# A change to a kernel

A Trainium2 kernel in raw Bass. Each change is traced through the code before it is run; then its result is given, and at the end why.

## The inputs

From the reference program:

~~~python
D_MODEL = 2048
BATCH = 1
SEQ = 256
DEPTH = 1
MLA_HEADS = 8
QK_NOPE = 128
QK_ROPE = 64
V_HEAD = 128
Q_LORA = 512
KV_LORA = 512
ROPE_THETA = 10000.0
SWA_Q_HEADS = 16
SWA_KV_HEADS = 2
SWA_GROUP = SWA_Q_HEADS // SWA_KV_HEADS
SWA_HEAD_DIM = 64
WINDOW = 128
BLOCK = 128
REL_BUCKETS = 32
REL_MAX_DIST = 128
MLP_HIDDEN = 4 * D_MODEL
EPS = 1e-6
MLA_WIDTH = MLA_HEADS * V_HEAD
SWA_WIDTH = SWA_Q_HEADS * SWA_HEAD_DIM
MIX_WIDTH = MLA_WIDTH + SWA_WIDTH
SWA_KV_WIDTH = SWA_KV_HEADS * SWA_HEAD_DIM
IN_WIDTH = Q_LORA + KV_LORA + QK_ROPE + SWA_WIDTH + 2 * SWA_KV_WIDTH
IN_SPLIT_POINTS = (
    Q_LORA,
    Q_LORA + KV_LORA,
    Q_LORA + KV_LORA + QK_ROPE,
    Q_LORA + KV_LORA + QK_ROPE + SWA_WIDTH,
    Q_LORA + KV_LORA + QK_ROPE + SWA_WIDTH + SWA_KV_WIDTH,
)
SGU_WIDTH = D_MODEL // 2
SGU_CHUNK = 128
SGU_GROUPS = 8
SGU_GROUP_DIM = SGU_WIDTH // SGU_GROUPS
HY_WIDTH = D_MODEL // 2
HY_ORDER = 2
HY_SHORT = 3
HY_EMB = 33
HY_BANDS = (HY_EMB - 1) // 2
def setup_inputs(seed=0):
    out = dict(first_inputs(seed))
    for name, value in second_inputs(seed + 1).items():
        if name != "x":
            out[name + "_2"] = value
    return out
def setup_inputs(seed=0):
    import zlib
    import numpy as np
    out = dict(_drawn_inputs(seed))
    spreads = {}
    factors = {'attn_norm': 3.325,
     'q_a_norm': 8.0,
     'kv_a_norm': 6.016,
     'sinks': 8.0,
     'b_ada_2': 8.0,
     'b_in_2': 8.0,
     'sgu_ln_g_2': 192.368,
     'sgu_ln_b_2': 200.0,
     'sgu_b_2': 200.0,
     'hy_conv_w_2': 2.876,
     'hy_conv_b_2': 8.0,
     'hy_w1_2': 7.767,
     'hy_b1_2': 8.0,
     'hy_w2_2': 6.526,
     'hy_b2_2': 8.0,
     'hy_freq_2': 8.0,
     'hy_w3_2': 5.813,
     'hy_skip_2': 2.994,
     'w_branch_b_2': 2.927,
     'b_o_2': 200.0,
     'ln1_b_2': 2.831,
     'b_m1_2': 8.0,
     'b_m2_2': 8.0,
     'ln2_b_2': 2.749,
     'sgu_w_2': 3.071}
    for name, (base, spread) in spreads.items():
        noise = np.random.default_rng([zlib.crc32(name.encode()), seed]).standard_normal(out[name].shape)
        drawn = base * np.exp(spread * noise) if base else spread * noise
        out[name] = __import__('jax').numpy.asarray(drawn.astype(out[name].dtype))
    for name, factor in factors.items():
        out[name] = (out[name] * factor).astype(out[name].dtype)
    return out
~~~

## The kernel

This version passes the check below. Parts that the changes do not touch are left out, as marked.

~~~python
import math
from contextlib import ExitStack
import concourse.bass as bass
import numpy as np
from concourse import mybir
F32 = mybir.dt.float32
F32R = mybir.dt.float32r
I32 = mybir.dt.int32
BF16 = mybir.dt.bfloat16
ALU = mybir.AluOpType
ACT = mybir.ActivationFunctionType
AX = mybir.AxisListType
P = 128
D = 2048
S = 256
NB = S // P
DC = D // P
Q_LORA = 512
KV_LORA = 512
# ... lines 20 to 22 left out
HALF = ROPE // 2
# ... lines 24 to 27 left out
EPS = 1e-6
# ... lines 29 to 38 left out
T_IN, T_KR, T_QB, T_KVB, T_WOUT = 0, 18, 19, 22, 26
T_MLP1 = 42
T_Z = 170
T_BA, T_BB, T_WO, T_MLP2 = 242, 250, 258, 274
SWA_0, MLA_0 = 9, T_WOUT
N_TILES = 402
U_IN, U_QB, U_KVB, U_WOUT, U_MLP1, U_Z = 0, 10, 16, 24, 32, 80
U_BA, U_BB, U_WO, U_MLP2, U_END = 116, 124, 132, 136, 184
QT, QU = 32, 12
UPT, UPU = 16, 8
N_ADA = 96
WOUT_ORDER = [(n, k) for n in range(4) for k in range(2)] + [(0, 2), (1, 2), (0, 3), (1, 3), (2, 2), (2, 3), (3, 2), (3, 3)]
def stream_order():
    order, a = [("w", w) for w in range(T_MLP1 + 2)], 0
    for step in range(T_MLP1, T_BA):
# ... lines 54 to 62 stand in the diff
            order.append(("a", a))
            a += 1
    assert a == N_ADA
    return order + [("w", w) for w in range(T_BA + 2, N_TILES)]
ORDER = stream_order()
WHERE = {what: n for n, what in enumerate(ORDER)}
def place(w):
    return WHERE["w", w]
def job(w):
    if w == T_KR:
        return "narrow", U_IN + 9, 0
    if w < T_QB:
        return "feat", U_IN + w // 2, 8 * (w % 2)
    if w < T_WOUT:
        return "pair", U_QB + 2 * (w - T_QB), 0
# ... lines 78 to 80 left out
    if T_Z <= w < T_BA:
        l = (0, 2, 1, 3)[w - T_Z] if w < T_Z + 4 else w - T_Z
        return "feat", U_Z + l // 2, 8 * (l % 2)
    if T_BA <= w < T_BB:
        return "column", U_BA + w - T_BA, 0
    if T_BB <= w < T_WO:
        return "half", U_BA + w - T_BA, 0
    if T_WO <= w < T_MLP2:
        return "tok", U_WO + (w - T_WO) // 4, 4 * ((w - T_WO) % 4)
    t0, u0 = (T_MLP1, U_MLP1) if w < T_Z else (T_MLP2, U_MLP2)
# ... lines 91 to 93 left out
    if l < UPT:
        return "up", u0 + QU * q + l // 2, 8 * (l % 2)
    return "tok", u0 + QU * q + UPU + (l - UPT) // 4, 4 * (l % 4)
# ... lines 97 to 99 left out
def ends(w):
    kind, u, k0 = job(w)
    if T_WOUT <= w < T_MLP1:
        return k0 in (4, 12)
    return kind in ("column", "half", "pair", "narrow") or k0 == (12 if kind == "tok" else 8)
def columns_of(w):
    return TILE // 2 if w == T_KR else TILE
# ... lines 107 to 127 left out
def _program(nc, dram, out, ctx):
    names = {}
    def sem(name):
        if name not in names:
            names[name] = ctx.enter_context(nc.semaphore(name))
        return names[name]
    A0 = -(-nc.sbuf_base // 64) * 64
    ctx.enter_context(nc.sbuf_tensor("arena", [P, 53200], F32))
    def at(name, shape, dt, off):
        return nc.alloc_sbuf_tensor_at(name, shape, dt, offset=A0 + off)
    K = 1024
# ... lines 139 to 148 left out
    Z = 144 * K
# ... lines 150 to 172 left out
    F0 = 64 * K
    c_q = at("c_q", [P, LC, 2 * S], F32R, F0)
    c_kv = at("c_kv", [P, LC, 2 * S], F32R, F0 + 8 * K)
    c_raw = at("c_raw", [P, 2 * LC, S], F32, F0 + 16 * K)
    steps = at("steps", [P, 2, 16, P], BF16, F0 + 24 * K)
    v_tok = at("v_tok", [P, NB, NH * P], F32, F0 + 24 * K)
    sqf = at("sqf", [P, 4, S], F32, Z + 50 * K)
    aside = at("aside", [P, 2, D], F32, F0)
    kr_raw = at("kr_raw", [ROPE, S], F32, F0 + 16 * K)
    rep = at("rep", [ROPE, 2, P], F32, Z + 48 * K + 512)
    diag = at("diag", [P, NB, P], F32, F0 + 16 * K)
    bias = at("bias", [P, SWH, 3 * P], F32, Z)
    q_nope = at("q_nope", [P, NH, S], F32, Z)
    k_nope = at("k_nope", [P, NH, S], F32, Z + 8 * K)
    v_feat = at("v_feat", [P, NH, S], F32, Z + 16 * K)
    q_swa = at("q_swa", [P, NPAIR, S], F32, Z + 24 * K)
    q_rope = at("q_rope", [P, 4, S], F32, Z + 24 * K)
    rope_tmp = at("rope_tmp", [P, 4, S], F32, Z + 28 * K)
    k_swa = at("k_swa", [P, S], F32, Z + 32 * K)
    v_swa = at("v_swa", [P, S], F32, Z + 33 * K)
    k_rope = at("k_rope", [P, 2, S], F32, Z + 34 * K)
    cos = at("cos", [P, S], F32, Z + 36 * K)
    sin = at("sin", [P, S], F32, Z + 37 * K)
    tev = at("tev", [P, 2, 2, S], F32, Z + 50 * K)
    r_x = at("r_x", [P, S], F32, Z + 38 * K)
    r_q = at("r_q", [P, S], F32, Z + 39 * K)
    r_kv = at("r_kv", [P, S], F32, Z + 40 * K)
    vs_tok = at("vs_tok", [P, NB, P], F32, Z + 41 * K)
    prob_a = at("prob_a", [P, 2, 3 * P], F32, Z + 42 * K)
    prob_b = at("prob_b", [P, 2, 3 * P], F32, F0 + 28 * K)
    prob_t = at("prob_t", [P, 6, P], F32, Z + 45 * K)
    st = at("st", [P, 32], F32, Z + 48 * K)
    pos_i = at("pos_i", [P, S], I32, Z + 42 * K)
# ... lines 206 to 271 left out
    evac_done = sem("evac_done")
    ada_mac = sem("ada_mac")
    def acc(u):
        b = 2 * (u % 2)
        return ps[:, b:b + 2, 0:S]
    def summed(e, u, w):
        if T_QB <= w < T_WOUT and u % 2 == 0:
            e.wait_ge(sem("half_done"), w - T_QB + 1)
        else:
            e.wait_ge(tile_done, w + 1)
# ... lines 282 to 324 left out
    def _(pool):
# ... lines 326 to 329 left out
        pool.dma_start(ident[:], dram["ident"]).then_inc(sem("consts_loaded"), 16)
        pool.dma_start(mask[:], dram["window"]).then_inc(sem("consts_loaded"), 16)
        pool.dma_start(rep[:], dram["rep"]).then_inc(sem("consts_loaded"), 16)
        pool.memset(mod[:], 0.0).then_inc(sem("mod_cleared"), 1)
        pool.wait_ge(sem("bias_taken"), 6)
# ... lines 335 to 355 left out
        pool.wait_ge(tile_done, T_Z)
# ... lines 357 to 370 left out
        pool.wait_ge(evac_done, U_MLP2)
# ... lines 372 to 375 left out
    def _(pe):
        def weights_moved(w, rhs, k0, nj, u, off, first, last, ready):
            for j in range(nj):
# ... lines 379 to 381 left out
                for c in range(2):
                    a = off + (j * 2 + c) * P
                    o2 = acc(u)[:, c]
# ... lines 385 to 389 left out
        def narrow(w, rhs, u):
            for k in range(DC):
                o2 = acc(u)[0:ROPE, 0]
# ... lines 393 to 438 left out
        def tile(w, rhs, ready=None, hook=None):
# ... lines 440 to 449 left out
            elif kind == "tok":
                if ready is not None:
                    pe.wait_ge(*ready(k0 // 4))
                mm = tokens_moved(w, rhs, k0, u, first, ends(w))
            elif kind == "narrow":
                mm = narrow(w, rhs, u)
            elif kind == "column":
                mm = column_by_column(w, rhs, u)
            elif kind == "up":
                mm = both_halves(w, rhs, k0, 8, u, first, ends(w), ready, hook)
            else:
                if hook is not None:
                    weights_moved(w, rhs, k0, 4, u, 0, first, False, ready)
                    hook()
                    mm = weights_moved(w, rhs, k0 + 4, 4, u, 1024, False, ends(w), ready)
                else:
                    mm = weights_moved(w, rhs, k0, 8, u, 0, first, ends(w), ready)
# ... lines 467 to 472 left out
        def c_sums(i):
            pe.wait_ge(sem("c_squared"), i + 1)
            pe.wait_ge(sem("scores_taken"), NPAIR)
            stats(sqf, 4, True, True, bank=4 + i).then_inc(sem("c_summed"), 1)
# ... lines 477 to 488 left out
        def swa_scores(b):
            for h in range(2):
                a = slice(64 * h, 64 * h + 64)
                for c0, qb, n in ((0, 0, P), (P, 1, S)):
                    mm = pe.matmul(ps[:, 4 + h, c0:c0 + n], q_swa[a, b, qb * P:qb * P + P],
                                   k_swa[a, 0:n], start=True, stop=True)
            return mm
        def head_scores(h):
# ... lines 497 to 500 left out
            for c0, qb, n in ((0, 0, P), (P, 1, S)):
# ... lines 502 to 504 left out
                pe.matmul(o2, q_rope[a, 2 * s, qc], k_rope[a, 0, 0:n], start=False, stop=False)
                mm = pe.matmul(o2, q_rope[a, 2 * s + 1, qc], k_rope[a, 1, 0:n], start=False, stop=True)
# ... lines 507 to 536 left out
                mm = pe.matmul(o2[:, P:S], vs_tok[:, 1, a], prob_t[:, 3 * h + 2, :], start=False, stop=True)
            return mm
        def attend(b):
            if b:
                pe.wait_ge(sem("probs_t_ready"), 2 * b)
                swa_values(b - 1).then_inc(sem("values_ready"), 1)
            if b + 1 < NPAIR:
                pe.wait_ge(sem("scores_taken"), b + 1)
                swa_scores(b + 1).then_inc(sem("scores_ready"), 1)
            if b < NPAIR:
                pe.wait_ge(sem("probs_ready"), b + 1)
                if b:
                    pe.wait_ge(sem("attn_out"), b)
# ... lines 550 to 558 stand in the diff
            if 1 <= w <= 6:
                ch = w - 1
# ... lines 561 to 569 stand in the diff
                    for i in range(3):
                        mm = pe.matmul(o2, steps[:, ch % 2, k, :], rel_part[:, i, :], start=(i == 0), stop=(i == 2))
                mm.then_inc(sem("bias_summed"), 1)
            if w == T_QB - 2:
                c_sums(0)
            if w == SWA_0 - 1:
                pe.wait_ge(evac_done, U_IN + 2)
                pe.wait_ge(sem("bias_taken"), 6)
                for j in range(NB):
# ... lines 579 to 584 stand in the diff
                    pe.wait_ge(sem("vs_taken"), 1)
                if b + 1 < NPAIR:
                    pe.wait_ge(evac_done, U_IN + 2 + (b + 1) // 2)
                attend(b)
        for w in range(T_QB, T_WOUT):
            if w == T_QB:
                pe.wait_ge(sem("cq_split"), 1)
            if w == T_KVB:
# ... lines 593 to 599 stand in the diff
                for c in range(2):
                    mm = pe.matmul(ps[:, 7, c * S:c * S + S], rep[:, c, :], kr_raw[:], start=True, stop=True)
                mm.then_inc(sem("kr_spread"), 1)
            if w in (MLA_0 - 3, MLA_0 - 2):
                j = w - (MLA_0 - 3)
                pe.wait_ge(evac_done, U_QB + 8 + 2 * j)
                if j == 0:
                    pe.wait_ge(sem("kr_taken"), 1)
                else:
                    pe.wait_ge(sem("v_taken"), 1)
                for h in range(4):
                    for t in range(NB):
                        mm = pe.transpose(ps[:, 6 + t, h * P:h * P + P], v_feat[:, 4 * j + h, t * P:t * P + P], ident[:])
                mm.then_inc(sem("v_turned"), 1)
            if w == MLA_0 - 1:
                pe.wait_ge(sem("rope_done"), 2)
                pe.wait_ge(sem("c_taken"), 2)
                pe.wait_ge(sem("v_taken"), 2)
                pe.wait_ge(evac_done, U_QB + 12)
                head_scores(0)
                head_scores(1)
        def m_turn(n):
            pe.wait_ge(evac_done, U_MLP1 - 4 + n + 1)
# ... lines 623 to 625 left out
        for w in range(T_WOUT, T_MLP1):
            i = w - T_WOUT
            if i == 0:
                pe.wait_ge(sem("swa_split"), 1)
# ... lines 630 to 668 left out
        def mlp(t0, u0, rhs_ready, hook=None, after=None):
            for w in range(t0, t0 + 4 * QT):
                q, l = divmod(w - t0, QT)
                if l < UPT:
                    if t0 == T_MLP2 and w == t0 + 1:
# ... lines 674 to 677 left out
                elif l < UPT + 4:
                    tile(w, hs, lambda g: (evac_done, u0 + QU * q + 2 * (g + 1)))
# ... lines 680 to 683 left out
                if t0 == T_MLP2 and w == T_MLP2 + 8:
# ... lines 685 to 697 left out
        for w in range(T_Z, T_BA):
            if w == T_Z + 1:
                pe.wait_ge(sem("f_lo"), 3)
            tile(w, xs, (lambda g: (sem("f_lo"), g + 1)) if w < T_Z + 4 else None,
                 (lambda: turn_normed("f", 3)) if w == T_Z else None)
            if w == T_Z + 9:
                pe.wait_ge(evac_done, U_Z + 4)
                stats(z_v, SGUC, True, True).then_inc(sem("v_meaned"), 1)
            if w == T_Z + 13:
# ... lines 707 to 709 left out
            if w in (T_Z + 16, T_Z + 18):
                j = (w - T_Z - 16) // 2
# ... lines 712 to 719 left out
            if w == T_Z + 20:
# ... lines 721 to 728 left out
        def turn_input(i):
# ... lines 730 to 734 left out
            else:
                pe.wait_ge(evac_done, U_Z + 26 + 2 * half)
# ... lines 737 to 767 left out
        for half in range(2):
            pe.wait_ge(sem("yb_split"), half + 1)
            for w in range(T_BB, T_BB + 2):
# ... lines 771 to 777 left out
        for w in range(T_BB + 2, T_WO):
            tile(w, y_b)
            if w == T_BB + 4:
                pe.wait_ge(sem("g1_diags"), 1)
                rows().then_inc(sem("g1_spread"), 1)
        for w in range(T_WO, T_MLP2):
            tile(w, mixs, (lambda g: (evac_done, U_BB + 2 * (g + 1))) if w < T_WO + 4 else None)
        for n in range(3):
            turn_normed("ln1", n)
        mlp(T_MLP2, U_MLP2, lambda g: (sem("ln1_lo"), g + 1), hook=lambda: turn_normed("ln1", 3))
        pe.wait_ge(evac_done, U_END)
# ... lines 789 to 795 left out
    def _(act):
        def split(w):
            n = place(w)
            act.wait_ge(loaded[n % RING], 16 * (n // RING + 1))
            if w >= HIGH:
                act.wait_ge(tile_done, w - HIGH + 1)
            m = columns_of(w)
            act.activation(w_hi[:, w % HIGH, 0:m], stage[:, n % RING, 0:m], ACT.Copy).then_inc(hi_ready, 1)
        def square_block(n, u_end, last=False):
            if not last:
                act.wait_ge(evac_done, u_end - 4 + n + 1)
            if n or u_end == U_Z:
                act.wait_ge(sem("block_squared"), n + (0 if u_end == U_MLP1 else 4))
            for t in range(NB):
                if last:
                    act.wait_ge(*((sem("first_half_added"), 1) if t == 0 else (evac_done, u_end)))
# ... lines 812 to 814 left out
        def root():
            roots[0] += 1
            act.wait_ge(sem("var_ready"), roots[0])
            act.activation(vb[:], va[:], ACT.Sqrt).then_inc(sem("root_ready"), 1)
# ... lines 819 to 852 left out
        split(0)
        act.wait_ge(sem("cols_loaded"), 16)
        for g in range(4):
# ... lines 856 to 859 left out
            if g == 1:
                split(1)
# ... lines 862 to 877 left out
        def latent(i):
            act.wait_ge(evac_done, U_IN + 7 + 2 * i)
            if i:
                act.wait_ge(sem("c_summed"), 1)
            act.activation(sqf[:], c_raw[:, 4 * i:4 * i + 4, :], ACT.Square).then_inc(sem("c_squared"), 1)
            for c in range(LC):
                act.activation((c_q, c_kv)[i][:, c, 0:S], c_raw[:, 4 * i + c, :], ACT.Copy,
                               scale=col(("q_a_norm", "kv_a_norm")[i], c)).then_inc(sem("c_hi"), 1)
        def swa_out(b):
            act.wait_ge(sem("values_ready"), b + 1)
            act.activation(q_swa[:, b, :], ps[:, 6, 0:S], ACT.Copy).then_inc(sem("attn_out"), 1)
        for w in range(T_IN, T_QB):
# ... lines 890 to 900 stand in the diff
                split(3)
                act.wait_ge(sem("tokens_loaded"), 16 * NB)
                for t in range(NB):
                    act.activation(aside[:, t], resid[:, t, :], ACT.Square, accum_out=sums[:, t, 0:1]).then_inc(
                        sem("x_squared"), 1)
                token_root()
            if w == 8:
                for i, t in enumerate((sin, cos)):
                    act.wait_ge(sem("angle_ready"), i + 1)
                    act.activation(t[:], t[:], ACT.Sin).then_inc(sem("angle_done"), 1)
            if w == SWA_0 - 1:
                act.wait_ge(sem("vs_turned"), 1)
                act.activation(vs_tok[:], ps[:, 7, 0:S].rearrange("p (a b) -> p a b", b=P), ACT.Copy).then_inc(
                    sem("vs_taken"), 1)
            if w == T_KR - 4:
                latent(0)
            if w == T_KR:
                root()
                latent(1)
        act.wait_ge(tile_done, T_QB)
        act.wait_ge(sem("attn_out"), NPAIR)
# ... lines 922 to 929 stand in the diff
            if w in (MLA_0 - 3, MLA_0 - 2):
                j = w - (MLA_0 - 3)
                act.wait_ge(sem("v_turned"), j + 1)
                act.activation(v_tok[:, :, 4 * j * P:4 * (j + 1) * P], ps[:, 6:8, :], ACT.Copy).then_inc(
                    sem("v_taken"), 1)
        def head_exp(h):
            act.wait_ge(sem("head_max"), h + 1)
            prob = prob_a[:, h % 2]
            for j, a in ((0, slice(0, P)), (1, slice(P, 3 * P))):
                act.activation(prob[:, a], prob[:, a], ACT.Exp, bias=st[:, 10 + j:11 + j],
                               accum_out=st[:, 14 + j:15 + j]).then_inc(sem("head_exp"), 1)
        def head_take_turned(h):
# ... lines 942 to 955 left out
        for w in range(T_WOUT, T_MLP1):
            i = w - T_WOUT
            split(w + 2)
# ... lines 959 to 968 left out
            if i == 13:
                act.wait_ge(sem("c_loaded"), 16)
                act.activation(cond[:], c_row[:], ACT.Sigmoid).then_inc(sem("cond_gate"), 1)
        def take_up(u, w):
            i = up_count(u)
            b = 2 * (u % 2)
            act.wait_ge(tile_done, w + 1)
            act.wait_ge(evac_done, u if i % UPU == 0 else u - 1)
            if i == 0:
                act.wait_ge(sem("block_squared"), 4)
            act.activation(tev[:, u % 2], ps[:, b:b + 2, S:2 * S], ACT.Copy).then_inc(cross_ready, 1)
            j = i % UPU
# ... lines 981 to 988 stand in the diff
            a = w - T_MLP1
            if a in (11, 16):
                act.wait_ge(sem("hid_arg"), 1 if a == 11 else 2)
                act.activation(hid[:], hid_a[:], ACT.Sin).then_inc(sem("hid_sin"), 1)
            if a == 14:
                act.wait_ge(sem("delta_loaded"), 16)
                for j in range(NB):
                    act.activation(win[:, :, j, :], delta[:], ACT.Exp, scale=col("negt", j)).then_inc(
                        sem("win_ready"), 1)
            for i in range(4):
                if w == filter_tile(i) + 6:
                    act.wait_ge(sem("spectrum_made"), i + 1)
                    if i:
                        act.wait_ge(sem("spectrum_stored"), 16 * i)
                    act.activation(k_made[:], ps[:, 4:8, :], ACT.Copy).then_inc(sem("spectrum_taken"), 1)
            kind, u, _ = job(w)
            if kind == "up" and ends(w):
                take_up(u, w)
            n = u - U_Z + 4
            if n > 0 and job(w - 1)[1] == u - 1:
                square_block(n - 1, U_Z)
        act.activation(root_[:], r_two[:], ACT.Sqrt)
# ... lines 1011 to 1017 stand in the diff
            kind, u, _ = job(w)
            i = u - U_Z
            if w == T_Z + 12:
                act.wait_ge(sem("v_centered"), 1)
                for g in range(2):
                    act.activation(sq[:, g], z_v[:, 4 * g:4 * g + 4, :], ACT.Square).then_inc(sem("v_squared"), 1)
            if ends(w):
                summed(act, u, w)
                if i < 4:
                    dst, fn = z_v[:, 2 * i:2 * i + 2, :], ACT.Gelu
                elif i < 8:
                    dst, fn = z_u[:, 2 * i - 8:2 * i - 6, :], ACT.Gelu
                elif i < 16:
                    dst, fn = mixacc[:, 2 * i - 16:2 * i - 14, :], ACT.Sigmoid
                elif i < 24:
                    dst, fn = gate_b[:, 2 * i - 32:2 * i - 30, :], ACT.Sigmoid
                else:
                    act.wait_ge(evac_done, u - 1)
                    dst, fn = tev[:, u % 2], ACT.Identity
                for c in range(2):
                    ins = act.activation(dst[:, c, :], acc(u)[:, c], fn, bias=col("b_in", 2 * i + c))
                ins.then_inc(psum_free[u % 2], 1)
                act.wait_ge(psum_free[u % 2], u // 2 + 1)
                act.nop().then_inc(evac_done if i < 24 else sem("z_ready"), 1)
            if w == T_Z + 14:
                root()
            if w in (T_Z + 16, T_Z + 18):
                j = (w - T_Z - 16) // 2
# ... lines 1046 to 1048 left out
            if w == T_Z + 27:
# ... lines 1050 to 1055 left out
            act.activation(u_tok[:], ps[:, 4:6, :], ACT.Copy).then_inc(sem("u_ready"), 1)
        def take_yb(half):
            act.wait_ge(sem("conv_out"), 3 + half)
            act.wait_ge(sem("u_spectrum"), 4)
            act.activation(y_b[:, 4 * half:4 * half + 4, 0:S], z_h[:, 4 * half:4 * half + 4, :],
                           ACT.Copy).then_inc(sem("yb_hi"), 1)
        for w in range(T_BA, T_BB):
            if (w - T_BA) % 2 == 0 and w > T_BA:
                split(w + 2)
                take_input((w - T_BA) // 2)
            elif w == T_BA:
                take_input(0)
# ... lines 1068 to 1078 stand in the diff
            act.activation(mixs[:, c:c + 2, 0:S], tev[:, u % 2], ACT.Copy).then_inc(sem("mix_hi"), 1)
            if w == T_BB + 5:
# ... lines 1081 to 1091 stand in the diff
            kind, u, _ = job(w)
            if kind == "up" and ends(w):
                take_up(u, w)
            if w == T_MLP2 + 9:
                act.wait_ge(sem("g2_spread"), 1)
                act.activation(g2_row[:].rearrange("p (b c) -> p b c", b=4), ps[:, 4:8, :], ACT.Copy).then_inc(
                    sem("g2_ready"), 1)
        token_root()
        act.wait_ge(sem("ln2_scaled"), 1)
        scale_block("ln2", 2)
        scale_block("ln2", 3)
        for n in range(4):
# ... lines 1104 to 1115 left out
    def _(dve):
# ... lines 1117 to 1121 left out
        tt, ts, stt = dve.tensor_tensor, dve.tensor_scalar, dve.scalar_tensor_tensor
        def split(w):
            slot = place(w) % RING
            dve.wait_ge(hi_ready, w + 1)
            m = columns_of(w)
            tt(w_lo[:, slot, 0:m], stage[:, slot, 0:m], f(w_hi[:, w % HIGH, 0:m]), ALU.subtract).then_inc(lo_ready, 1)
        def rsqrt(bank, n, eps, dst, k):
            link(ts(va[:], ps[:, bank, 0:S], 1.0 / n, eps, ALU.mult, ALU.add))
            dve.nop().then_inc(sem("var_ready"), 1)
            dve.wait_ge(sem("root_ready"), k)
            link(dve.reciprocal(vb[:], vb[:]))
            link(tt(vc[:], vb[:], vb[:], ALU.mult))
            link(tt(vc[:], vc[:], va[:], ALU.mult))
            link(ts(vc[:], vc[:], -0.5, 1.5, ALU.mult, ALU.add))
            link(tt(dst, vb[:], vc[:], ALU.mult))
        roots = [0]
        def token_rsqrt(src, n, eps):
            link(ts(var[:], src, 1.0 / n, eps, ALU.mult, ALU.add))
            dve.nop().then_inc(sem("token_var_ready"), 1)
# ... lines 1141 to 1152 left out
        def took_done(ins, u):
            took(ins, u)
            dve.nop().then_inc(evac_done, 1)
        split(0)
        dve.wait_ge(sem("cols_loaded"), 16)
        for i in range(DC):
# ... lines 1159 to 1165 left out
            if i == 7:
                split(1)
# ... lines 1168 to 1221 left out
        def chunk_steps(ch):
            part, half = divmod(ch, 2)
            qb, kb = ((0, 0), (1, 0), (1, 1))[part]
            pq = pos_f[:, qb * P:qb * P + P].unsqueeze(1).broadcast_to([P, 16, P])
            a = (kb * 2 + half) * 16
            pk = posk_f[:, a:a + 16].unsqueeze(2).broadcast_to([P, 16, P])
            if ch >= 2:
                dve.wait_ge(sem("bias_summed"), ch - 1)
            stt(steps[:, ch % 2], pq, col("thr"), pk, ALU.subtract, ALU.is_ge).then_inc(sem("steps_ready"), 1)
        def take_bias(ch):
            dve.wait_ge(sem("bias_summed"), ch + 1)
            src = ps[:, 4 + 2 * (ch % 2):6 + 2 * (ch % 2), :].rearrange("p b (k g h) -> p h g (b k)", k=8, g=4)
            a = slice(ch * 64, ch * 64 + 64)
            tt(bias[:, :, a].rearrange("p h (g k) -> p h g k", g=4), src,
               mask[:, a].rearrange("p (g k) -> p g k", g=4).unsqueeze(1).broadcast_to([P, SWH, 4, 16]),
               ALU.add).then_inc(sem("bias_taken"), 1)
        positions()
        for w in range(T_IN, T_QB):
# ... lines 1240 to 1251 stand in the diff
                tt(diag[:], ident[:].unsqueeze(1).broadcast_to([P, NB, P]),
# ... lines 1253 to 1271 stand in the diff
                    took_done(tt(dst, t, over(r_x, 2), ALU.mult), u)
            if 1 <= w <= 6:
                take_bias(w - 1)
            if w == 7:
                angles()
            if w == T_KR - 4:
                latent(0)
            if w == T_KR - 1:
                dve.wait_ge(sem("c_summed"), 1)
                rsqrt(4, Q_LORA, EPS, r_q[:], 1)
        latent(1)
        def rope(x1, x2, signal):
            tt(rope_tmp[:, 0, :], x1, cos[:], ALU.mult)
            tt(rope_tmp[:, 1, :], x2, sin[:], ALU.mult)
            tt(rope_tmp[:, 2, :], x2, cos[:], ALU.mult)
            link(tt(rope_tmp[:, 3, :], x1, sin[:], ALU.mult))
            tt(x1, rope_tmp[:, 0, :], rope_tmp[:, 1, :], ALU.subtract)
            link(tt(x2, rope_tmp[:, 2, :], rope_tmp[:, 3, :], ALU.add))
            if signal is not None:
# ... lines 1291 to 1296 stand in the diff
                t = acc(u)
                i = u - U_QB
                if i < 4:
                    dst = q_nope[:, 2 * i:2 * i + 2, :]
                elif i < 6:
                    dst = q_rope[:, 2 * i - 8:2 * i - 6, :]
                elif i < 10:
                    dst = v_feat[:, 2 * i - 12:2 * i - 10, :]
# ... lines 1305 to 1324 stand in the diff
        def head_max(h):
            dve.wait_ge(sem("head_scored"), h + 1)
            if h >= 2:
                dve.wait_ge(sem("head_turned"), h - 1)
            prob = prob_a[:, h % 2]
            stt(prob, ps[:, 4 + h % 2, 0:3 * P], MLA_SCALE, mask[:], ALU.mult, ALU.add).then_inc(
                sem("head_scores_taken"), 1)
            dve.wait_ge(sem("head_scores_taken"), h + 1)
            dve.tensor_reduce(st[:, 6:7], prob[:, 0:P], AX.X, ALU.max)
            link(dve.tensor_reduce(st[:, 7:8], prob[:, P:3 * P], AX.X, ALU.max))
            ts(st[:, 10:12], st[:, 6:8], -1.0, None, ALU.mult).then_inc(sem("head_max"), 1)
        def head_norm(h):
# ... lines 1337 to 1354 left out
        for w in range(T_WOUT, T_MLP1):
# ... lines 1356 to 1358 left out
            split(w + 2)
# ... lines 1360 to 1365 left out
            if i == 14:
# ... lines 1367 to 1369 left out
                dve.nop().then_inc(sem("cond_made"), 1)
            _, u, _ = job(w)
            if ends(w):
                summed(dve, u, w)
# ... lines 1374 to 1376 left out
                took_done(ins, u)
        def condition(w):
            n = place(w) + 1
            kind, a = ORDER[n]
            if kind == "a":
                dve.wait_ge(loaded[n % RING], 16 * (n // RING + 1))
                src = stage[:, n % RING, :]
                stt(src, src, 1.0, cond[:], ALU.mult, ALU.mult, accum_out=mod[:, a:a + 1]).then_inc(ada_mac, 1)
        def take_up(u, second):
            i = up_count(u)
            j = i % UPU
            t = tev[:, u % 2]
            dve.wait_ge(cross_ready, i + 1)
            main = ps[:, 2 * (u % 2):2 * (u % 2) + 2, 0:S]
            if second:
                k = 2 * i - 2 * 4 * UPU
                stt(t[:, 0], main[:, 0], col("b_m1", k), t[:, 0], ALU.add, ALU.add)
                took(stt(t[:, 1], main[:, 1], col("b_m1", k + 1), t[:, 1], ALU.add, ALU.add), u)
            else:
                took(tt(t, main, t, ALU.add), u)
            stt(t, t, 0.0, t, ALU.max, ALU.mult).then_inc(squared, 1)
            dve.wait_ge(act_hi, i + 1)
# ... lines 1399 to 1407 stand in the diff
                dve.wait_ge(sem("block_squared"), 4)
                link(dve.tensor_reduce(sum_[:], sums[:], AX.X, ALU.add))
                link(ts(var[:], sum_[:], 1.0 / D, EPS, ALU.mult, ALU.add))
                link(dve.reciprocal(r_two[:], var[:]))
            a = w - T_MLP1
            if a in (9, 13):
                i = 0 if a == 9 else 1
                dve.wait_ge(sem("hid_pre"), i + 1)
                link(ts(hid_b[:], ps[0:64, 4, 0:S], col(("hb1", "hb2")[i], 0, 1, 64), col("freq", 0, 1, 64), ALU.add,
                        ALU.mult))
                turn_back(hid_a[:], hid_b[:], hid_n[:], 0.0, sem("hid_arg"))
            for i in range(4):
# ... lines 1420 to 1430 left out
            if w == T_Z - 6:
# ... lines 1432 to 1436 left out
            if not ends(w):
# ... lines 1438 to 1440 left out
            else:
                n = (u - U_MLP1) % QU - UPU
                summed(dve, u, w)
                for t in range(NB):
                    a = resid[:, t, block(n)]
                    ins = stt(a, ps[:, 2 * (u % 2) + t, :], r_two[:, t:t + 1], a, ALU.mult, ALU.add)
                    if w == T_Z - 1 and t == 0:
                        ins.then_inc(sem("first_half_added"), 1)
                took_done(ins, u)
# ... lines 1450 to 1472 left out
            normed(name, 0)
            normed(name, 1)
            normed_lower(name, 0, sh, sc)
            normed_lo(name, 0)
            normed_lower(name, 1, sh, sc)
            normed_lo(name, 1)
            normed_lower(name, 2, sh, sc)
            normed_lo(name, 2)
            normed_lower(name, 3, sh, sc)
            normed_lo(name, 3)
        dve.wait_ge(sem("block_squared"), 8)
        link(dve.tensor_reduce(sum_[:], sums[:], AX.X, ALU.add))
# ... lines 1485 to 1492 stand in the diff
            _, u, _ = job(w)
            if ends(w):
                i = u - U_Z
                if i >= 24:
                    dve.wait_ge(sem("z_ready"), i - 23)
                    t = tev[:, u % 2]
                    for c in range(2):
                        k = 2 * (i - 24) + c
                        link(ts(z_h[:, k, :], t[:, c, :], col("conv_w", HYC + k), col("conv_b", k), ALU.mult,
                                ALU.add))
                        link(stt(z_h[:, k, 1:S], t[:, c, 0:S - 1], col("conv_w", k), z_h[:, k, 1:S], ALU.mult,
                                 ALU.add))
                        ins = stt(z_h[:, k, 0:S - 1], t[:, c, 1:S], col("conv_w", 2 * HYC + k), z_h[:, k, 0:S - 1],
                                  ALU.mult, ALU.add)
                    ins.then_inc(evac_done, 1)
            if w == T_Z + 11:
                dve.wait_ge(evac_done, U_Z + 4)
# ... lines 1510 to 1512 left out
            if w == T_Z + 14:
                dve.wait_ge(sem("v_summed"), 2)
                rsqrt(5, 1024, LN_EPS, vb[:], 3)
# ... lines 1516 to 1519 left out
            if w == T_Z + 23:
                dve.wait_ge(sem("mixed"), 1)
                dve.wait_ge(evac_done, U_Z + 8)
# ... lines 1523 to 1525 left out
            if w == T_Z + 26:
                tt(z_v[:], z_v[:], z_u[:], ALU.mult).then_inc(sem("gated"), 1)
            if w == T_Z + 29:
# ... lines 1529 to 1561 left out
            dve.wait_ge(sem("yb_hi"), half + 1)
            tt(y_b[:, 4 * half:4 * half + 4, S:2 * S], z_h[:, 4 * half:4 * half + 4, :],
               f(y_b[:, 4 * half:4 * half + 4, 0:S]), ALU.subtract).then_inc(sem("yb_split"), 1)
        for w in range(T_BA, T_BB):
            split(w + 2)
            l = w - T_BA
            if l % 2:
                multiply(l // 2)
            u = U_BA + l
            summed(dve, u, w)
            c = 2 * l
            took_done(tt(mixacc[:, c:c + 2, :], mixacc[:, c:c + 2, :], one_bank(u), ALU.mult), u)
# ... lines 1574 to 1579 stand in the diff
            return tt(diags[:], ident[:].unsqueeze(1).broadcast_to([P, DC, P]),
                      mod[:, c0:c0 + DC].unsqueeze(2).broadcast_to([P, DC, P]), ALU.mult)
        def mix_lo(u):
            c = 2 * (u - U_BB)
# ... lines 1584 to 1590 stand in the diff
            if w == T_BB + 2:
                spread(32).then_inc(sem("g1_diags"), 1)
            summed(dve, u, w)
            t = tev[:, u % 2]
            dve.wait_ge(evac_done, u - 1)
            c = 2 * (u - U_BB)
            took(tt(t, acc(u), gate_b[:, c:c + 2, :], ALU.mult), u)
            tt(t, t, mixacc[:, c:c + 2, :], ALU.add).then_inc(sem("mix_ready"), 1)
        mix_lo(U_WO - 1)
        def moment(t, n):
            return dve.bn_stats(moments[:, t, n, :], resid[:, t, block(n)])
        def means():
            for t in range(NB):
                ins = dve.bn_aggr(mean_var[:, t, :], moments[:, t])
# ... lines 1605 to 1612 stand in the diff
            if k0 == 4:
                if n == 0:
                    dve.wait_ge(sem("step_rows_loaded"), 32)
                    dve.wait_ge(sem("g1_ready"), 1)
                tt(bo_row[:, b], bo_row[:, b], g1_row[:, b], ALU.mult)
                for t in range(NB):
                    ins = stt(resid[:, t, b], resid[:, t, b], ALPHA, fn_row[:, b], ALU.mult, ALU.mult)
                link(ins)
            if k0 == 8:
                for t in range(NB):
                    ins = tt(resid[:, t, b], resid[:, t, b], bo_row[:, b], ALU.add)
                link(ins)
            if ends(w):
                summed(dve, u, w)
                for t in range(NB):
                    ins = tt(step_t[:, t], ps[:, 2 * (u % 2) + t, :], g1_row[:, b], ALU.mult)
                took(ins, u)
                for t in range(NB):
                    ins = tt(resid[:, t, b], resid[:, t, b], step_t[:, t], ALU.add)
                link(ins)
                moment(0, n)
                moment(1, n).then_inc(evac_done, 1)
        dve.wait_ge(evac_done, U_MLP2)
# ... lines 1636 to 1642 stand in the diff
            kind, u, _ = job(w)
            q, l = divmod(w - T_MLP2, QT)
            if w == T_MLP2 + 4:
                spread(80).then_inc(sem("g2_diags"), 1)
                dve.wait_ge(sem("ln1_rows_loaded"), 32)
                dve.wait_ge(sem("ln1_turned"), 4)
            if q == 0 and l in (6, 8):
                t = l // 2 - 3
                link(stt(resid[:, t, :], resid[:, t, :], ALPHA, lg_row[:], ALU.mult, ALU.mult))
            if q == 0 and l in (10, 12):
                t = l // 2 - 5
                link(stt(resid[:, t, :], lb_row[:], ALPHA, resid[:, t, :], ALU.mult, ALU.add))
            if not ends(w):
# ... lines 1656 to 1658 left out
            else:
                n = (u - U_MLP2) % QU - UPU
                b = block(n)
                summed(dve, u, w)
# ... lines 1663 to 1682 left out
                ins.then_inc(evac_done, 1)
        dve.wait_ge(evac_done, U_END)
# ... lines 1685 to 1695 left out
def tiles_of(w, n_units, rows):
# ... lines 1697 to 1700 left out
    elif steps == 8:
# ... lines 1702 to 1711 left out
def lay_out(a):
    f32 = np.float32
    w = a["w_in"][0]
    cq, ckv, kr, q_s, k_s, v_s = np.split(w, np.cumsum([Q_LORA, KV_LORA, ROPE, SWH * SWD, P]), axis=1)
# ... lines 1716 to 1721 left out
    rope = qb[:, :, P:].reshape(Q_LORA, 2, 4, 2, HALF).transpose(0, 1, 3, 2, 4).reshape(Q_LORA, -1)
    w_qb = np.concatenate([qb[:, :, :P].reshape(Q_LORA, -1), rope], axis=1)
    kvb = a["w_kv_b"][0].reshape(KV_LORA, NH, 2, P)[:, :, ::-1].transpose(0, 2, 1, 3).reshape(KV_LORA, -1)
# ... lines 1725 to 1733 left out
    first = np.concatenate([tiles_of(w_in, 9, D), kr, tiles_of(w_qb, 6, Q_LORA), tiles_of(kvb, 8, KV_LORA),
# ... lines 1735 to 1741 left out
    at = np.array([place(i) for i in range(N_TILES)])
# ... lines 1743 to 1775 left out
    before = np.where(k > q, 0.0, MASKED).astype(f32)
# ... lines 1777 to 1821 left out
~~~

## The check

Each version is built for the chip and then run in the instruction-level simulator with its race detector on. The run must end, and the outputs must be finite and agree with the reference within bounds. A version can fail by a data race, a semaphore race, a deadlock, NaN or inf, wrong values, a read of memory that it has not written, or a refusal by the build. The simulator fills memory that was never written with NaN and refuses most reads of bytes that still belong to an earlier tile.

## Change 1, to the kernel above

~~~diff
--- before.py
+++ after.py
@@ -54,9 +54,11 @@
         order.append(("w", step + 2))
         q, l = divmod(step - T_MLP1, QT)
         if step >= T_Z:
-            due = 72 + min(24, (step - T_Z + 1) * 2 // 5)
+            due = 72 + min(24, max(0, step - T_Z - 3) * 2 // 5)
         elif l < UPT:
-            due = 18 * q + 7 * (l + 1) // 16
+            due = 18 * q + (9 if q == 3 else 7) * (l + 1) // 16
+        elif q == 3:
+            due = 63 + min(9, 9 * (l - UPT + 1) // 11)
         else:
             due = 18 * q + 7 + 11 * (l - UPT + 1) // 16
         if a < min(due, N_ADA):
@@ -550,9 +552,10 @@
                 turn_probs(b).then_inc(sem("probs_turned"), 1)
         for w in range(T_IN, T_QB):
             tile(w, xin, (lambda g: (sem("xin_ready"), g + 1)) if w < T_IN + 2 else None)
-            if w == 1:
+            if w == 3:
                 pe.wait_ge(sem("ones_ready"), 1)
                 pe.wait_ge(sem("rx_diag"), 1)
+                pe.wait_ge(sem("bias_taken"), 2)
                 for t in range(NB):
                     mm = pe.matmul(ps[:, 7, t * P:t * P + P], ones[:], diag[:, t, :], start=True, stop=True)
                 mm.then_inc(sem("rx_spread"), 1)
@@ -561,9 +564,9 @@
                 pe.wait_ge(sem("steps_ready"), ch + 1)
                 if ch == 0:
                     pe.wait_ge(sem("rel_split"), 1)
-                elif ch == 1:
+                elif ch == 3:
                     pe.wait_ge(sem("rx_taken"), 1)
-                else:
+                elif ch > 1:
                     pe.wait_ge(sem("bias_taken"), ch - 1)
                 for k in range(16):
                     o2 = ps[:, 4 + 2 * (ch % 2) + k // 8, (k % 8) * 4 * SWH:(k % 8 + 1) * 4 * SWH]
@@ -579,6 +582,8 @@
                     mm = pe.transpose(ps[:, 7, j * P:j * P + P], v_swa[:, j * P:j * P + P], ident[:])
                 mm.then_inc(sem("vs_turned"), 1)
                 swa_scores(0).then_inc(sem("scores_ready"), 1)
+            if w == T_KR:
+                c_sums(1)
             if SWA_0 <= w <= SWA_0 + NPAIR:
                 b = w - SWA_0
                 if b == 0:
@@ -593,7 +598,6 @@
                 pe.wait_ge(sem("ckv_split"), 1)
             tile(w, c_q if w < T_KVB else c_kv)
             if w == T_QB:
-                c_sums(1)
                 pe.wait_ge(evac_done, U_IN + 10)
                 pe.wait_ge(sem("consts_loaded"), 48)
                 pe.wait_ge(sem("attn_out"), NPAIR)
@@ -890,11 +894,11 @@
             b = w - SWA_0
             if 1 <= b <= NPAIR:
                 take_turned(b - 1)
+            if w != 1:
+                split(w + 2)
             if 0 <= b < NPAIR:
                 softmax_exp(b)
                 act.activation(st[:, 22:26], st[:, 18:22], ACT.Exp).then_inc(sem("sink_exp"), 1)
-            if w != 1:
-                split(w + 2)
             if 1 <= b <= NPAIR:
                 swa_out(b - 1)
             if w == 0:
@@ -922,8 +926,9 @@
         act.activation(xin[:, 0:NH, 0:S], q_swa[:], ACT.Copy).then_inc(sem("swa_hi"), 1)
         for w in range(T_QB, T_WOUT):
             split(w + 2)
+            if w == T_QB:
+                root()
             if w == T_QB + 1:
-                root()
                 act.wait_ge(sem("kr_spread"), 1)
                 act.activation(k_rope[:], ps[:, 7, :].rearrange("p (c s) -> p c s", c=2), ACT.Copy).then_inc(
                     sem("kr_taken"), 1)
@@ -981,8 +986,7 @@
             act.wait_ge(squared, i + 1)
             act.activation(hs[:, 2 * j:2 * j + 2, 0:S], tev[:, u % 2], ACT.Copy).then_inc(act_hi, 1)
         for w in range(T_MLP1, T_Z):
-            if w < T_Z - 1:
-                split(w + 2)
+            split(w + 2)
             if w == T_MLP1:
                 square_block(3, U_MLP1)
                 m_hi(3)
@@ -1011,7 +1015,6 @@
         square_block(3, U_Z, True)
         token_root()
         into_stage("f", 0, 16)
-        split(T_Z + 1)
         act.wait_ge(sem("spectrum_stored"), 64)
         for w in range(T_Z, T_BA):
             split(w + 2)
@@ -1068,11 +1071,12 @@
                 split(w + 2)
             else:
                 split(w + 2)
-            if w == T_BB - 2:
-                take_yb(0)
+        take_yb(0)
+        split(T_BB + 2)
         take_yb(1)
         for w in range(T_BB, T_WO):
-            split(w + 2)
+            if w > T_BB:
+                split(w + 2)
             u = U_BB + w - T_BB
             act.wait_ge(sem("mix_ready"), u - U_BB + 1)
             c = 2 * (u - U_BB)
@@ -1081,11 +1085,10 @@
                 act.wait_ge(sem("g1_spread"), 1)
                 act.activation(g1_row[:].rearrange("p (b c) -> p b c", b=4), ps[:, 4:8, :], ACT.Copy).then_inc(
                     sem("g1_ready"), 1)
-        for w in range(T_WO, T_MLP2 - 1):
+        for w in range(T_WO, T_MLP2):
             split(w + 2)
         token_root()
         into_stage("ln1", 48, 64)
-        split(T_MLP2 + 1)
         for w in range(T_MLP2, N_TILES):
             if w + 2 < N_TILES:
                 split(w + 2)
@@ -1240,12 +1243,12 @@
             b = w - SWA_0
             if 0 <= b < NPAIR:
                 softmax_max(b, SWA_SCALE, bias[:, 2 * b:2 * b + 2, :], True)
+            split(w + 2)
             if 0 <= b < NPAIR:
                 softmax_norm(b, True)
-            split(w + 2)
             if w == 0:
                 chunk_steps(0)
-            if w == 1:
+            if w == 2:
                 dve.wait_ge(sem("x_squared"), NB)
                 token_rsqrt(sums[:, :, 0], D, EPS)
                 dve.wait_ge(sem("consts_loaded"), 48)
@@ -1253,19 +1256,20 @@
                    r_tok[:].unsqueeze(2).broadcast_to([P, NB, P]), ALU.mult).then_inc(sem("rx_diag"), 1)
             if 1 <= w <= 5:
                 chunk_steps(w)
-            if w == 1:
+            if w == 3:
                 dve.wait_ge(sem("rx_spread"), 1)
                 link(dve.tensor_copy(r_x[:], ps[:, 7, 0:S]))
                 dve.nop().then_inc(sem("rx_taken"), 1)
+                summed(dve, U_IN, 1)
+                t = acc(U_IN)
+                tt(k_swa[:], t[:, 0, :], r_x[:], ALU.mult)
+                took_done(tt(v_swa[:], t[:, 1, :], r_x[:], ALU.mult), U_IN)
             _, u, _ = job(w)
-            if ends(w):
+            if ends(w) and w > 1:
                 summed(dve, u, w)
                 t = acc(u)
                 i = u - U_IN
-                if i == 0:
-                    tt(k_swa[:], t[:, 0, :], r_x[:], ALU.mult)
-                    took_done(tt(v_swa[:], t[:, 1, :], r_x[:], ALU.mult), u)
-                elif i == 9:
+                if i == 9:
                     took_done(tt(kr_raw[:], t[0:ROPE, 0, :], r_x[0:ROPE, :], ALU.mult), u)
                 else:
                     dst = q_swa[:, 2 * i - 2:2 * i, :] if i < 5 else c_raw[:, 2 * i - 10:2 * i - 8, :]
@@ -1291,6 +1295,10 @@
                 dve.nop().then_inc(signal, 1)
         for w in range(T_QB, T_WOUT):
             split(w + 2)
+            if w == T_QB:
+                dve.wait_ge(sem("c_summed"), 2)
+                rsqrt(5, KV_LORA, EPS, r_kv[:], 2)
+                dve.nop().then_inc(sem("c_taken"), 2)
             _, u0, _ = job(w)
             for u in range(u0, u0 + 2):
                 summed(dve, u, w)
@@ -1305,20 +1313,17 @@
                 else:
                     dst = k_nope[:, 2 * i - 20:2 * i - 18, :]
                 took_done(tt(dst, t, over(r_q if i < 6 else r_kv, 2), ALU.mult), u)
-            if w == T_QB:
+            if w in (T_KVB - 1, T_KVB):
+                s = w - T_KVB + 1
+                dve.wait_ge(evac_done, U_QB + 6)
+                rope(q_rope[:, 2 * s], q_rope[:, 2 * s + 1], sem("rope_done") if s else None)
+            if w == T_KVB + 2:
+                dve.wait_ge(sem("swa_split"), 1)
+            if w == T_QB + 1:
                 dve.wait_ge(sem("swa_hi"), 1)
                 tt(xin[:, 0:NH, S:2 * S], q_swa[:], f(xin[:, 0:NH, 0:S]), ALU.subtract).then_inc(sem("swa_split"), 1)
-            if w == T_QB + 1:
-                dve.wait_ge(sem("c_summed"), 2)
-                rsqrt(5, KV_LORA, EPS, r_kv[:], 2)
-                dve.nop().then_inc(sem("c_taken"), 2)
-            if w == T_KVB - 1:
                 dve.wait_ge(sem("swa_split"), 1)
                 dve.wait_ge(sem("angle_done"), 2)
-                dve.wait_ge(evac_done, U_QB + 6)
-                for s in range(2):
-                    rope(q_rope[:, 2 * s], q_rope[:, 2 * s + 1], sem("rope_done") if s else None)
-            if w == T_KVB:
                 dve.wait_ge(sem("kr_taken"), 1)
                 rope(k_rope[:, 0, :], k_rope[:, 1, :], sem("rope_done"))
         dve.wait_ge(sem("causal_loaded"), 16)
@@ -1399,9 +1404,8 @@
             tt(hs[:, 2 * j:2 * j + 2, S:2 * S], t, f(hs[:, 2 * j:2 * j + 2, 0:S]), ALU.subtract).then_inc(
                 evac_done, 1)
         for w in range(T_MLP1, T_Z):
-            if w < T_Z - 1:
-                split(w + 2)
-                condition(w + 2)
+            split(w + 2)
+            condition(w + 2)
             if w == T_MLP1:
                 m_lo(3)
             if w == T_MLP1 + 1:
@@ -1485,8 +1489,6 @@
         token_rsqrt(sum_[:], D, EPS)
         dve.nop().then_inc(sem("f_scaled"), 1)
         into_stage("f", 0, 16)
-        split(T_Z + 1)
-        condition(T_Z + 1)
         for w in range(T_Z, T_BA):
             split(w + 2)
             condition(w + 2)
@@ -1574,6 +1576,7 @@
             if l in (2, 4, 6):
                 gate(l // 2 - 1)
         yb_lo(0)
+        split(T_BB + 2)
         gate(3)
         yb_lo(1)
         def spread(c0):
@@ -1584,7 +1587,8 @@
             dve.wait_ge(sem("mix_hi"), u - U_BB + 1)
             tt(mixs[:, c:c + 2, S:2 * S], tev[:, u % 2], f(mixs[:, c:c + 2, 0:S]), ALU.subtract).then_inc(evac_done, 1)
         for w in range(T_BB, T_WO):
-            split(w + 2)
+            if w > T_BB:
+                split(w + 2)
             u = U_BB + w - T_BB
             if w > T_BB:
                 mix_lo(u - 1)
@@ -1605,8 +1609,7 @@
             link(ins)
             token_rsqrt(mean_var[:, :, 1], 1, LN_EPS)
         for w in range(T_WO, T_MLP2):
-            if w < T_MLP2 - 1:
-                split(w + 2)
+            split(w + 2)
             _, u, k0 = job(w)
             n = u - U_WO
             b = block(n)
@@ -1636,7 +1639,6 @@
         means()
         minus_mean().then_inc(sem("ln1_scaled"), 1)
         into_stage("ln1", 48, 64)
-        split(T_MLP2 + 1)
         for w in range(T_MLP2, N_TILES):
             if w + 2 < N_TILES:
                 split(w + 2)
~~~

### Trace

1. The hunks in order.
- `stream_order`: new `due` for steps in q == 3 and for T_Z onwards; it alters ORDER, WHERE and ring slots.
- PE, T_IN loop: the `rx_spread` matmuls (bank 7) move from w == 1 to w == 3 with an added wait `bias_taken` 2; the `rx_taken` wait moves from ch == 1 to ch == 3.
- PE: `c_sums(1)` (bank 5) moves from T_QB to T_KR.
- ACT, T_IN loop: `split(w + 2)` goes before `softmax_exp`. In T_QB the second `root()` moves to w == T_QB.
- ACT, T_MLP1, T_BB and T_WO loops: splits move earlier; `take_yb(0)` moves behind the T_BA loop.
- DVE, T_IN loop: `split` before `softmax_norm`; the token rsqrt and `rx_diag` move from w == 1 to w == 2; `rx_taken` and the evacuation of U_IN move to w == 3.
- DVE, T_QB loop: rsqrt of r_kv, both ropes and the `swa_split` write are moved.
- DVE, later loops: splits and `condition` move as on ACT; `split(T_BB + 2)` goes between `yb_lo(0)` and `gate(3)`.

2. `stream_order`: does `assert a == N_ADA` still hold? In q == 3, at l = 15, due = 54 + 9 * 16 // 16 = 63. At l = 16, due = 63 + 9 // 11 = 63, and at l = 26, 63 + 9 = 72. In T_Z, step 241 gives max(0, 241 - 170 - 3) = 68, 68 * 2 // 5 = 27, capped to 24, so due = 96. The slopes stay below one per step and one "a" is added per step, so a reaches 96. The assertion holds.

3. ACT at the start of the T_IN loop. Before the loop, `split(0)` and `split(1)` raise `hi_ready` to 2. At w = 0, b = -9, so no softmax branch runs. `if w != 1: split(w + 2)` is `split(2)`, giving 3. Then `if w == 0:` runs `split(3)`, giving 4, the two Square activations that raise `x_squared` to NB = 2, and `token_root()`. At w = 1 the split is skipped. At w = 2 comes `split(4)`, which would give 5. Thus `split(4)` stands behind `token_root()` in ACT's program, and the Trainium skill states that each engine has its own instruction stream and that the ScalarE queue is strict FIFO.

4. What does `token_root()` wait for? Its body is left out. The printed half on DVE, `token_rsqrt`, computes `var` and then executes `dve.nop().then_inc(sem("token_var_ready"), 1)`; the printed sibling `root()` waits on `var_ready` before its Sqrt. The name `token_var_ready` has its signal on DVE, and the root needs `var`, so ACT's first token root needs the first `token_rsqrt`. Its other printed calls also pair with a DVE `token_rsqrt` one for one.

5. DVE at the start of its loop. `split(0)` and `split(1)` run before it. At w = 0: `split(2)` waits `hi_ready` 3, met; `chunk_steps(0)`. At w = 1: `split(3)` waits `hi_ready` 4, met by ACT at w = 0; then `chunk_steps(1)`. The old text ran `token_rsqrt` right here, between `split(3)` and `chunk_steps(1)`, so `token_var_ready` came with only four high splits done. In the new text w = 1 goes on to `take_bias(0)`, which waits `bias_summed` 1.

6. Is `take_bias(0)` reached? PE after `tile(1)` runs ch = 0, waiting `steps_ready` 1 and `rel_split` 1. Tile 1 needs `lo_ready` for tile 1, given. The deferral of the U_IN evacuation does not hold PE, since U_IN uses banks 0 and 1 and U_IN + 1 uses banks 2 and 3. So w = 1 ends.

7. DVE at w = 2. The new order in the trip is `split(w + 2)`, then `if w == 2:` with `x_squared` and `token_rsqrt`. `split(4)` issues `dve.wait_ge(hi_ready, w + 1)`, that is `hi_ready >= 5`. From step 3 the value is 4, and the fifth increment is ACT's `split(4)`, behind `token_root()`. Can another increment supply it? `hi_ready` is raised in the printed code only inside ACT's `split`, once a tile, in tile order; the splits printed before it are 0, 1, 2 and 3. The DVE wait for the fifth comes before the only first signal of `token_var_ready`. ACT waits on DVE's `token_rsqrt`, and DVE waits on ACT's `split(4)`. The cycle closes with no dependence on timing.

8. Could PE or a DMA break it? PE feeds `tile_done`, `bias_summed` and `rx_spread`; none raises `hi_ready` or `token_var_ready`. PE runs tiles 2 and 3 from lo splits already made, then stops at w == 3 on `rx_diag`, which DVE also gives at w == 2. It only joins the wait.

9. Remaining places. Bank 7 at PE w == 3: ch = 1 uses banks 6 and 7 and its matmuls come at w == 2; `bias_taken` 2 orders the read before the overwrite, and ch = 3, the next user, waits `rx_taken`. This closes. Deferred U_IN at DVE w == 3: it waits `summed` for tile 1 and precedes U_IN + 1's evacuation, so `evac_done` keeps its order; tile 4 needs U_IN's banks only after this, and DVE's w = 3 needs from ACT no more than `split(5)`.

10. `c_sums(1)` at T_KR needs `c_squared` 2 from ACT `latent(1)`, at ACT w == T_KR after `root()`. That needs evacuation up to U_IN + 9, which DVE gives at w = 17, and `c_summed` 1 from `c_sums(0)` at T_QB - 2. No cycle shows. `rope(k_rope)` at T_QB + 1 waits `kr_taken`, given by ACT at T_QB + 1 after `kr_spread`, which PE signals after T_QB. It closes on the printed lines.

11. The forecast weighs one certain fault against no other found. The earliest trips of the T_IN loop leave ACT inside `token_root()` and DVE at `hi_ready >= 5`, on every schedule, with no output stored. The sole unseen piece is the wait inside `token_root`, which the printed signal `token_var_ready` implies. The forecast is a deadlock.

Verdict before the run: it deadlocks (chance of passing: 3 in 100).

### Result

The version failed with a data race.

~~~text
RaceCondition: Single-core race (core 0)
READ(mask_63) without proper synchronization with prior op WRITE(mask_63) that updates consts_loaded to 32, but this READ only waited on consts_loaded >= 0. The prior op is SDMA packets on SWDGE queue 0 (qPoolDynamic) engines 0,1,2,3,4,5,6,7,8,9,10,11,12,13,14,15 (#4 on engine 0).
Prior Instruction I-1185 :  PL DMACopy out=[dt.float32@mask_63_set:[[384, 128], [1, 384]]] in=[dt.float32@window_set:[[384, 128], [1, 384]]] queue=qPoolDynamic mode=Copy oob_is_err=True cce_op=AluOpType.bypass single_packet=False ant_dge_precooked=False  update:S[consts_loaded]+=16
Current Instruction I-18607 : DVE TensorTensor wait:S[bias_summed]>=1 out=[dt.float32@bias_88_set:[[6144, 128], [384, 16], [1, 64]]] in=[dt.float32@ps_set+2048:[[4096, 128], [1, 16], [16, 4], [64, 16]], dt.float32@mask_63_set:[[384, 128], [0, 16], [1, 64]]] op=AluOpType.add  update:S[bias_taken]++1
~~~

## Trying a fix

The prior op is Pool's DMA of `window` into `mask`, which raises `consts_loaded` to 32; the reader is `take_bias(0)` on DVE, with `bias_summed` >= 1 and no wait on `consts_loaded`. The change moved `dve.wait_ge(sem("consts_loaded"), 48)` from w == 1 to w == 2 together with the `rx_diag` block, so `take_bias(0)` at w == 1 now precedes it. The wait belongs directly before that call; later trips inherit it. A second slip, steps 3 to 7 of the trace, stands behind it: DVE needs `hi_ready` 5 at w == 2 before `token_rsqrt`, while ACT's fifth high split follows `token_root()`, which likely waits for `token_var_ready`. Moving the root to ACT's w == 2, behind `split(4)`, matches DVE's new order and keeps the postponement.

~~~diff
--- before.py
+++ after.py
@@ -908,4 +908,5 @@
                     act.activation(aside[:, t], resid[:, t, :], ACT.Square, accum_out=sums[:, t, 0:1]).then_inc(
                         sem("x_squared"), 1)
+            if w == 2:
                 token_root()
             if w == 8:
@@ -1252,5 +1253,4 @@
                 dve.wait_ge(sem("x_squared"), NB)
                 token_rsqrt(sums[:, :, 0], D, EPS)
-                dve.wait_ge(sem("consts_loaded"), 48)
                 tt(diag[:], ident[:].unsqueeze(1).broadcast_to([P, NB, P]),
                    r_tok[:].unsqueeze(2).broadcast_to([P, NB, P]), ALU.mult).then_inc(sem("rx_diag"), 1)
@@ -1275,4 +1275,6 @@
                     dst = q_swa[:, 2 * i - 2:2 * i, :] if i < 5 else c_raw[:, 2 * i - 10:2 * i - 8, :]
                     took_done(tt(dst, t, over(r_x, 2), ALU.mult), u)
+            if w == 1:
+                dve.wait_ge(sem("consts_loaded"), 48)
             if 1 <= w <= 6:
                 take_bias(w - 1)
~~~

The full count of 48 covers `ident`, `mask` and `rep` before the first bias read and before `diag`. ACT then raises `hi_ready` to 5 before its first token root, so DVE reaches `token_rsqrt` and both continue. The new waits depend on nothing later in DVE. The remaining risk lies in the many other moved splits, the relocated rope and `c_sums(1)`, and left-out bodies, where a race or cycle could have been hidden. Chance of passing: 66 in 100.

The patched version passed the check.

The run confirms that the read of `mask` is now ordered, and the patched version, not run on a chip, is cured of that race. The wait stands in the same trip as before the change; only its postponement to w == 2 is given up, and the `rx_diag` block stays there. Moving `token_root()` rests on its left-out body, as the "likely" in the try admits, and no run tested that hunk alone.

## Why change 1 failed

The rule is in the message, and the Trainium skill's DMA page agrees: only the full completion count shows that the data has landed. Before the change the wait for 48 stood ahead of the first bias read in the same trip. Nothing else printed orders that read after the load.

A chip is exposed too: a late load would put stale `mask` values into `bias`.

The trace in hindsight. Steps 5 and 6 hold the miss. Step 5 visited "`take_bias(0)`, which waits `bias_summed` 1", step 6 concluded "So w = 1 ends", and neither asked who orders its `mask[:, a]` operand. Step 1 listed the move of the token rsqrt and `rx_diag` without the `consts_loaded` wait between them. Step 11's "no other found" rests on that miss, and its forecast of a deadlock as the outcome is false.

The cycle of steps 3 to 7 is not refuted. The race lies at DVE w == 1, ahead of the blocked `split(4)` at w == 2, so its report says nothing of the cycle. The `hi_ready` counts hold: 4 given, 5 needed. The patched version does not have this cycle, since `token_root()` now stands behind ACT's `split(4)`. That the failing version would hang without the race report is likely but not run. The error was to forecast a deadlock, which step 11 called certain though the wait in `token_root()` is left out, without checking the reads issued before it.

To carry over. When a semaphore wait moves to a later place in an engine's program, list every read and write on that engine between the old and new place, and check which of them relied on the wait, even when a later deadlock has already been found.
